# A change to a kernel

A Trainium2 kernel in raw Bass. Each change is traced through the code before it is run; then its result is given, and at the end why.

## The inputs

From the reference program:

~~~python
D_MODEL = 1024
BATCH = 1
SEQ = 512
DEPTH = 2
DEC_BATCH = 8
DEC_SEQ = 4
PAST_LEN = 1024
PAGE_SIZE = 128
W_CONV = D_MODEL // 4
W_POOL = D_MODEL // 4
W_ATTN = D_MODEL - W_CONV - W_POOL
N_HEADS = 8
HEAD_DIM = W_ATTN // N_HEADS
CONV_WIDTH = 3
POOL_WINDOWS = (2, 4, 8, 16)
POOL_GROUP = W_POOL // len(POOL_WINDOWS)
POOL_PREV = max(POOL_WINDOWS) - 1
IDX_HEADS = 8
IDX_DIM = 64
TOPK_MAX = 256
NUM_BUCKETS = 32
MAX_DISTANCE = 128
D_FF = ((8 * D_MODEL // 3 + 127) // 128) * 128
Q_BLOCK = 128
EPS = 1e-6
SPLITS = (W_CONV, W_CONV, W_CONV, W_POOL, W_ATTN, W_ATTN, W_ATTN, IDX_HEADS * IDX_DIM, IDX_DIM, IDX_HEADS)
D_IN = sum(SPLITS)
kernel_name = "hymba_conv_pool_dsa_macaron_step"
_drawn_inputs = setup_inputs
def setup_inputs(seed: int = 0) -> dict:
    key = jax.random.key(seed)
    ks = jax.random.split(key, 32)
    n_pages = PAST_LEN // PAGE_SIZE
    n_used = DEC_BATCH * n_pages
    n_phys = n_used + max(1, n_used // 4)
    f32 = jnp.float32
    def nrm(k, shape, scale=1.0):
        return jax.random.normal(k, shape, f32) * scale
    def gain(k, shape):
        return 1.0 + 0.01 * jax.random.normal(k, shape, f32)
    page_table = jax.random.permutation(ks[7], n_phys)[:n_used].reshape(DEC_BATCH, n_pages).astype(jnp.int32)
    return {
        'x_prompt': nrm(ks[0], (BATCH, SEQ, D_MODEL)),
        'x_sample': nrm(ks[1], (DEC_BATCH, DEC_SEQ, D_MODEL)),
        'cache_k': nrm(ks[2], (DEPTH, n_phys, PAGE_SIZE, N_HEADS, HEAD_DIM)),
        'cache_v': nrm(ks[3], (DEPTH, n_phys, PAGE_SIZE, N_HEADS, HEAD_DIM)),
        'cache_kidx': nrm(ks[4], (DEPTH, n_phys, PAGE_SIZE, IDX_DIM)),
        'state_conv': nrm(ks[5], (DEPTH, DEC_BATCH, CONV_WIDTH - 1, W_CONV)),
        'state_pool': nrm(ks[6], (DEPTH, DEC_BATCH, POOL_PREV, W_POOL)),
        'page_table': page_table,
        'norm_ffn1': gain(ks[8], (DEPTH, D_MODEL)),
        'ffn1_gate': nrm(ks[9], (DEPTH, D_MODEL, D_FF), D_MODEL ** -0.5),
        'ffn1_up': nrm(ks[10], (DEPTH, D_MODEL, D_FF), D_MODEL ** -0.5),
        'ffn1_down': nrm(ks[11], (DEPTH, D_FF, D_MODEL), D_FF ** -0.5),
        'norm_mix': gain(ks[12], (DEPTH, D_MODEL)),
        'w_in': nrm(ks[13], (DEPTH, D_MODEL, D_IN), D_MODEL ** -0.5),
        'conv_w': nrm(ks[14], (DEPTH, CONV_WIDTH, W_CONV), 0.5),
        'pool_w': nrm(ks[15], (DEPTH, len(POOL_WINDOWS), POOL_GROUP, POOL_GROUP), POOL_GROUP ** -0.5),
        'pool_scale': gain(ks[16], (DEPTH, W_POOL)),
        'w_o': nrm(ks[17], (DEPTH, D_MODEL, D_MODEL), D_MODEL ** -0.5),
        'norm_ffn2': gain(ks[18], (DEPTH, D_MODEL)),
        'ffn2_gate': nrm(ks[19], (DEPTH, D_MODEL, D_FF), D_MODEL ** -0.5),
        'ffn2_up': nrm(ks[20], (DEPTH, D_MODEL, D_FF), D_MODEL ** -0.5),
        'ffn2_down': nrm(ks[21], (DEPTH, D_FF, D_MODEL), D_FF ** -0.5),
        'rel_bias': nrm(ks[22], (NUM_BUCKETS, N_HEADS), 0.5),
        'norm_final': gain(ks[23], (D_MODEL,)),
    }
def setup_inputs(seed=0):
    import zlib
    import numpy as np
    out = dict(_drawn_inputs(seed))
    spreads = {}
    factors = {'norm_ffn1': 4.194,
     'norm_mix': 2.67,
     'pool_scale': 8.0,
     'norm_ffn2': 8.0,
     'norm_final': 5.796}
    for name, (base, spread) in spreads.items():
        noise = np.random.default_rng([zlib.crc32(name.encode()), seed]).standard_normal(out[name].shape)
        drawn = base * np.exp(spread * noise) if base else spread * noise
        out[name] = __import__('jax').numpy.asarray(drawn.astype(out[name].dtype))
    for name, factor in factors.items():
        out[name] = (out[name] * factor).astype(out[name].dtype)
    return out
~~~

## The kernel

This version passes the check below. Parts that the changes do not touch are left out, as marked.

~~~python
from contextlib import ExitStack
import numpy as np
import concourse.bass as bass
from concourse import mybir
F32 = mybir.dt.float32
F32R = mybir.dt.float32r
I32 = mybir.dt.int32
ACT = mybir.ActivationFunctionType
ALU = mybir.AluOpType
ds = bass.ds
P = 128
D, SEQ, DEPTH, DB, DT, PAST, PAGE = 1024, 512, 2, 8, 4, 1024, 128
DFF, NH, HD, IH, ID = 2816, 8, 64, 8, 64
WC, WP, WA = 256, 256, 512
NPG = PAST // PAGE
TOK = SEQ + DB * DT
HT = TOK // 2
KC = D // P
# ... lines 19 to 21 left out
LS = PAST + 8
# ... lines 23 to 29 left out
RAW_SLOTS, SPLIT_SLOTS = 3, 6
# ... lines 31 to 36 left out
NCONST = _n
NTD, NTP = LS + DT - 1, SEQ + P - 1
# ... lines 39 to 65 left out
def bucket_one_hots():
    dist = np.concatenate([PAST + DT - 1 - np.arange(NTD), SEQ - 1 - np.arange(NTP)])
# ... lines 68 to 82 left out
V_AT = {1: 0, 3: 1, 5: 2, 7: 3, 10: 4, 12: 5, 14: 6, 16: 7}
MIX += ['PL0']
for _n in range(18):
    MIX += [f'PL{_n + 1}'] * (_n < 15) + [f'PT{_n - 1}'] * (1 <= _n < 17) + [f'PO{_n - 2}'] * (_n >= 2) + ['SO0'] * (_n == 8)
MIX += ['SO1']
MIX += [f'WO{n}' for n in range(8)]
MIX_NO = {n: i for i, n in enumerate(MIX)}
assert len(MIX_NO) == len(MIX)
T_FFN = 1 + 4 + 12 * (FB - 1) + 8
T_MIX = len(MIX)
T_LAYER = 2 * T_FFN + T_MIX
T_START = 5 + 3
U_FFN, U_MIX = 6 * FB, 36
U_LAYER = 2 * U_FFN + U_MIX
X_LAYER = 8 * FB * 2 + 8
X_START = 5
# ... lines 99 to 105 stand in the diff
        sem_n = [0]
        def sem(name):
            sem_n[0] += 1
            return ctx.enter_context(nc.semaphore(name))
        base = 16512
        place = [base]
        def region(nbytes):
            at = place[0]
            place[0] += (nbytes + 31) // 32 * 32
            assert place[0] <= 229368, place[0]
            return at
        def at(name, shape, offset, dt=F32):
            return nc.alloc_sbuf_tensor_at(name, shape, dt, offset=offset)
        r_x, r_hhi, r_hlo = region(KC * TOK * 4), region(KC * TOK * 4), region(KC * TOK * 4)
        xT = at("xT", [P, KC, TOK], r_x)
        h_hi = at("h_hi", [P, KC, TOK], r_hhi, F32R)
        h_lo = at("h_lo", [P, KC, TOK], r_hlo, F32R)
# ... lines 123 to 125 left out
        strip = at("strip", [P, NH, SEQ], r_hhi)
# ... lines 127 to 132 left out
        yst = at("yst", [P, 2, D], r_cat)
# ... lines 134 to 144 left out
        w_hi = at("w_hi", [P, SPLIT_SLOTS, 1024], r_whi, F32R)
        w_lo = at("w_lo", [P, SPLIT_SLOTS, 1024], r_wlo, F32R)
        kpages = [kpages0, at("kpages1", [P, NPG, WA], r_wlo)]
        vpages = [at("vpages0", [P, NPG, WA], r_whi), at("vpages1", [P, NPG, WA], r_wlo), at("vpages2", [P, NPG, WA], r_hlo)]
        oh = at("oh", [32, NTD + NTP], r_whi)
# ... lines 150 to 170 left out
        tp_sb = at("tp_sb", [NH, NTP], r_pb + 2720)
# ... lines 172 to 179 left out
        cst = at("cst", [P, NCONST], region(NCONST * 4))
        rstd = at("rstd", [P, TOK], r_pb)
        vecs = at("vecs", [P, DEPTH * 32 + 8], region((DEPTH * 32 + 8) * 4))
# ... lines 183 to 191 left out
        rel_sb = at("rel_sb", [32, NH], region(32))
# ... lines 193 to 199 left out
        conv_st = at("conv_st", [6 * DB, 2, 2 * P], r_stage + 2304)
        ki_st = at("ki_st", [P, 5, ID], r_stage)
        C = lambda name, rows=P, n=None, off=0: cst[0:rows, CO[name] + off:CO[name] + off + (n or _CW[name])]
        ident = C('ident')
        halves = lambda ap: ap.rearrange("p (a b) -> p a b", a=2)
        WOFF = {1: 0, 2: 2 * P, 3: 5 * P}
        ps = ctx.enter_context(nc.psum_tensor("ps", [P, 8, 512], F32))
        pair = lambda p, rows=P, n=HT: ps[0:rows, 2 * p:2 * p + 2, 0:n]
        loaded = [sem(f"raw_loaded{r}") for r in range(RAW_SLOTS)]
        units_hi = sem("units_hi")
        units_split = sem("units_split")
        tiles = sem("tiles")
        x_updates = sem("x_updates")
        sq_done, ssum_done, rt_done, rstd_done = sem("sq_done"), sem("ssum_done"), sem("rt_done"), sem("rstd_done")
        normed_done, hhi_done, h_ready = sem("normed_done"), sem("hhi_done"), sem("h_ready")
        gained = sem("gained")
# ... lines 216 to 221 stand in the diff
        lv_done, st_loaded, pw_loaded, st_done = sem("lv_done"), sem("st_loaded"), sem("pw_loaded"), sem("st_done")
        z_done, wt_done, relu_done, iacc_done = sem("z_done"), sem("wt_done"), sem("relu_done"), sem("iacc_done")
        kidx_loaded = sem("kidx_loaded")
        kit_done, score_mm, srelu_done, sc_done = sem("kit_done"), sem("score_mm"), sem("srelu_done"), sem("sc_done")
        topk, masks_done = sem("topk_steps"), sem("masks_done")
        pool_chain = sem("pool_chain")
        ucx_done, d_done, qz_done = sem("ucx_done"), sem("d_done"), sem("qz_done")
        keys_padded = sem("keys_padded")
        tail_done, pm_done, kin_done, nat_done = sem("tail_done"), sem("pm_done"), sem("kin_done"), sem("nat_done")
        k_loaded = [[sem(f"k_loaded{b}_{hf}") for hf in range(2)] for b in range(2)]
        v_loaded = [sem(f"v_loaded{b}") for b in range(3)]
        keys_odd = sem("keys_odd_done")
        keys_done, logit_mm, lg_done, lgb_done = sem("keys_done"), sem("logit_mm"), sem("lg_done"), sem("lgb_done")
        slog_done, sexp_done, snorm_done = sem("slog_done"), sem("sexp_done"), sem("snorm_done")
        ptr_done, sout_mm, sout_done = sem("ptr_done"), sem("sout_mm"), sem("sout_done")
        own_done = sem("own_done")
        strip_loaded = sem("strip_loaded")
        plog_done, pexp_done, pnorm_done = sem("plog_done"), sem("pexp_done"), sem("pnorm_done")
        ppt_done, po_done = sem("ppt_done"), sem("po_done")
        cathi_done, cat_ready = sem("cathi_done"), sem("cat_ready")
        out_nat = [sem("out_nat0"), sem("out_nat1")]
        out_small, y_done = sem("out_small"), sem("y_done")
        s_y = [sem("out_y0"), sem("out_y1")]
        passed = {n: sem(f"passed_{n}") for n in ("sp", "act", "pool", "dve", "pe")}
# ... lines 246 to 252 left out
        def x0(l, ph):
            return l * X_LAYER + X_START + (0, 8 * FB, 8 * FB + 8, X_LAYER)[ph]
        def T(l, name):
            return tile0(l, 1) + MIX_NO[name] + 1
        def norm_no(l, ph):
            return l * 3 + ph
        TAIL = SEQ - 15
        NEWROWS = DB * DT
        rows_of = lambda t: P if t < 4 else NEWROWS
# ... lines 262 to 264 left out
        def _(sp):
            def load(l, ph, i, c, dst, src):
                hold(sp, "sp", units_split, unit0(l, ph) + 6 * i + c + 1)
                sp.dma_start(dst, src).then_inc(loaded[c % 3], 16)
# ... lines 269 to 274 left out
            def ffn(l, f):
                ph = 2 * f
                gate, up = (a[f'ffn{f + 1}_{n}'].rearrange("l (k p) f -> l p k f", p=P) for n in ('gate', 'up'))
                down = a[f'ffn{f + 1}_down']
                def gate_up(i, j, c0):
                    for n, w in enumerate((gate, gate, up, up)):
                        load(l, ph, j, c0 + n, k_rows(c0 + n), w[l, :, :, ds(i * 256 + P * (n % 2), P)])
                def down_rows(i, j, c0):
                    for m in range(2):
                        load(l, ph, j, c0 + m, raw[:, (c0 + m) % 3, :], down[l, ds(i * 256 + m * P, P), :])
                gate_up(0, 0, 0)
                if f == 0:
                    with sp.Fori(0, DB) as j:
                        gate_up(j + 1, j, 4)
                        hold(sp, "sp", tiles, tile0(l, 0) + 1)
                        index_pages(l, j, range(0, NPG // 2))
                        down_rows(j, j, 8)
                        index_pages(l, j, range(NPG // 2, NPG))
                with sp.Fori(0 if f else DB, FB - 1) as j:
# ... lines 294 to 300 stand in the diff
                for n, v in enumerate(('norm_ffn1', 'norm_mix', 'norm_ffn2')):
                    sp.dma_start(vrows[l * 32 + 8 * n:l * 32 + 8 * n + 8, :],
                                 a[v][l, :].rearrange("(c p) -> c p", p=P)).then_inc(s_in, 16)
                sp.dma_start(vrows[l * 32 + 24:l * 32 + 30, :],
                             a['conv_w'][l, :, :].rearrange("j (c p) -> (j c) p", p=P)).then_inc(s_in, 16)
                sp.dma_start(vrows[l * 32 + 30:l * 32 + 32, :],
                             a['pool_scale'][l, :].rearrange("(c p) -> c p", p=P)).then_inc(s_in, 16)
# ... lines 308 to 323 stand in the diff
            last_page = a['cache_k'].shape[1] - 1
            first_col = dict(QI=C_QI, CG=C_CG, XIN=C_XIN, BG=C_BG, U=C_U, Q=C_Q, K=C_K, V=C_V)
            def pages(l, b, pg0, n, dst, src, s):
                for pg in range(pg0, pg0 + n):
                    at_ = b * NPG + pg
                    page = sp.value_load(pt_sb[0:1, at_:at_ + 1], min_val=0, max_val=last_page)
                    sp.dma_start(dst[:, pg, :], src[l, page, :, :]).then_inc(s, 16)
            with sp.Fori(0, DEPTH) as l:
                ffn(l, 0)
                hold(sp, "sp", tiles, tile0(l, 0) + 1)
                sp.dma_start(srow[0:DB * 15, 0, :], a['state_pool'].rearrange("l b t c -> l (b t) c")[l, :, :]).then_inc(st_loaded, 16)
                sp.dma_start(srow[0:DB * 2, 1, :], a['state_conv'].rearrange("l b t c -> l (b t) c")[l, :, :]).then_inc(st_loaded, 16)
                for g in range(4):
                    r = 64 * (g % 2)
                    sp.dma_start(pw[r:r + 64, g // 2, r:r + 64], a['pool_w'][l, g, :, :]).then_inc(pw_loaded, 16)
                for c in range(4):
# ... lines 340 to 354 left out
                        hold(sp, "sp", tiles, T(l, f'KT{b - 2}_{2 * hf + 1}' if b >= 2 else 'V3'))
# ... lines 356 to 361 left out
                for t in range(5):
                    hold(sp, "sp", nat_done, l * 10 + 2 * t + 2)
                    for n, rows in (('k', kn_stage[:, t, :] if t < 4 else kn_last[:, :]), ('v', vn[0:rows_of(t), t, :])):
# ... lines 365 to 379 left out
                hold(sp, "sp", s_scr, 16)
                hold(sp, "sp", tiles, T(l, f'KT{DB - 2}_3'))
                for h in range(NH):
                    src = bass.AP(a['scratch'].tensor, h * P * NTP + P - 1, [[NTP - 1, P], [1, SEQ]])
                    sp.dma_start(strip[:, h, :], src).then_inc(strip_loaded, 16)
                for b in range(1, DB):
                    if b == 1:
                        hold(sp, "sp", tiles, T(l, f'KT{DB - 1}_3'))
# ... lines 388 to 392 left out
                hold(sp, "sp", tiles, T(l, 'PTN1'))
# ... lines 394 to 396 left out
            for t in range(5):
                sp.wait_ge(y_done, t + 1)
                dst = (a['y_prompt'][0, t * P:(t + 1) * P, :] if t < 4 else a['y_sample'].rearrange("b t d -> (b t) d"))
                sp.dma_start(dst, yst[0:rows_of(t), t % 2, :]).then_inc(s_y[t % 2], 16)
            sp.wait_ge(s_y[0], 48)
            sp.wait_ge(s_y[1], 32)
            sp.wait_ge(out_nat[0], DEPTH * 96)
            sp.wait_ge(out_nat[1], DEPTH * 64)
            sp.wait_ge(out_small, 16 + DEPTH * 16 * OUT_SMALL)
        @block.scalar
        def _(act):
# ... lines 408 to 411 left out
            def hi(l, ph, i, c, n=1024, slot_free=None):
                if slot_free is not None:
                    act.wait_ge(tiles, slot_free)
                act.wait_ge(loaded[c % 3], raw_loads(l, ph, i, c))
                act.activation(w_hi[:, c % 6, 0:n], raw[:, c % 3, 0:n], ACT.Copy).then_inc(units_hi, 1)
            AHEAD = 3
            def squares(k, xready, early=True, ahead=None):
                for c in range(KC):
                    act.wait_ge(x_updates, xready - (KC - 1 - c if early else 0))
                    if c >= 3:
                        act.wait_ge(ssum_done, k * (KC - 1) + c - 2)
                    slot = 1 + c % 2 if c else 0
                    act.activation(sq[:, slot, :], xT[:, c, :], ACT.Square).then_inc(sq_done, 1)
                    if ahead is not None and 4 <= c < 4 + AHEAD:
                        hi(ahead[0], ahead[1], 0, c - 4, ahead[2])
            def root(stats_done):
                act.wait_ge(tiles, stats_done)
                act.activation(halves(rstd[:, :]), pair(0), ACT.Sqrt, scale=1.0 / D, bias=epsb[:, 0:1]).then_inc(rt_done, 1)
            def split_h(l, ph):
                for c in range(KC):
                    act.wait_ge(normed_done, norm_no(l, ph) * KC + c + 1)
                    act.activation(h_hi[:, c, :], normed[:, c % 4, :], ACT.Copy,
# ... lines 434 to 437 left out
            def ffn(l, f):
# ... lines 439 to 441 left out
                if f == 0:
                    hi(l, ph, 0, 0)
                    hi(l, ph, 0, 1)
                split_h(l, ph)
                def silu_of(m, tile):
                    act.wait_ge(tiles, tile)
                    act.activation(halves(silu[:, m, :]), pair(m), ACT.Silu).then_inc(silu_done, 1)
                def act_high(i, down_done):
                    act.wait_ge(tiles, down_done)
                    for m in range(2):
                        act.wait_ge(gu_done, s0 + 2 * i + m + 1)
                        act.activation(act_hi[:, m, :], gated[:, m, :], ACT.Copy).then_inc(acthi_done, 1)
                for c in range(4):
                    if f == 0 or c + 2 >= AHEAD:
                        hi(l, ph, 0, c + 2)
                    if c < 2:
                        silu_of(c, t0 + 2 + c)
                act_high(0, t0 + 1)
                with act.Fori(0, FB - 1) as j:
                    for c in range(4, 10):
                        hi(l, ph, j, c + 2, slot_free=t0 + 12 * j + (-4, -3, 5, 5, 6, 7)[c - 4])
                        if c < 6:
                            act.wait_ge(gu_done, s0 + 2 * j + c - 3)
# ... lines 465 to 480 stand in the diff
                zdst = {'KI': ki[:, :], 'WI': wi[:, :]}
                for c in range(4):
                    zdst |= {f'QI{c}': qi[:, c, :], f'Q{c}': qT[:, c, :], f'K{c}': kT[:, c, :], f'V{c}': v_sb[:, c, :]}
                for j in range(2):
                    zdst |= {n + str(j): cz[:, q, :] for q, n in enumerate(('CG', 'XIN', 'BG', 'U'))}
                def z(name):
                    act.wait_ge(tiles, T(l, name))
                    act.activation(halves(zdst[name]), pair((Z_NO[name] + 2) % 4), ACT.Copy).then_inc(z_done, 1)
                def hi_m(c):
                    prev = c - 6
                    name = ('KI' if prev < 2 else Z_TILES[max(prev - 2, 1)] if prev < 28 else f'WO{prev - 28}')
                    hi(l, 1, 0, c, slot_free=T(l, name))
                def z_with_hi(first, last, ahead=4):
                    for n in range(first, last):
                        if n + ahead < 6:
                            hi(l, 1, 0, n + ahead)
# ... lines 497 to 503 stand in the diff
                    act.wait_ge(tiles, T(l, f'IS{n}'))
                    if n >= 2:
                        act.wait_ge(iacc_done, l * 27 + 2 * (n - 1))
                    act.activation(prelu[:, n % 2, :, 0:L], pair(2 + n % 2, P, L), ACT.Relu, scale=ID ** -0.5).then_inc(relu_done, 1)
                hold(act, "act", wt_done, l * 6 + 6)
                for b in range(DB):
                    act.wait_ge(tiles, T(l, f'KIT{b}'))
                    if b >= 2:
                        hold(act, "act", score_mm, l * DB + b - 1)
                    act.activation(kidxT[:, b % 2, 0:PAST].rearrange("p (a b) -> p a b", a=2), pair(2 + b % 2, ID, 512), ACT.Copy).then_inc(kit_done, 1)
                    act.activation(kidxT[:, b % 2, PAST:PAST + DT], ki[0:ID, SEQ + DT * b:SEQ + DT * (b + 1)], ACT.Copy).then_inc(kit_done, 1)
                    if b == 4:
                        act.wait_ge(score_mm, l * DB + 4)
                        act.activation(srelu[:, 0, :, :], ps[:, 0:3, 0:LT], ACT.Relu, scale=ID ** -0.5).then_inc(srelu_done, 1)
                act.wait_ge(score_mm, l * DB + DB)
                act.activation(srelu[:, 1, :, :], ps[:, 0:3, 0:LT], ACT.Relu, scale=ID ** -0.5).then_inc(srelu_done, 1)
                act.wait_ge(tiles, T(l, 'SC'))
                act.activation(work_s[:, :].rearrange("p (a b) -> p a b", a=3), ps[0:32, 4:7, 0:LT], ACT.Copy).then_inc(sc_done, 1)
                def tail_and_pooled(j):
# ... lines 523 to 527 left out
                    act.activation(halves(cat[:, 2 + j, :]), pair(1), ACT.Copy, scale=lv[:, POOL_SC + j:POOL_SC + j + 1]).then_inc(pm_done, 1)
# ... lines 529 to 540 left out
                for t in range(5):
                    act.wait_ge(tiles, T(l, f'NT{t}'))
                    bank = 2 * ((t + 1) % 4)
                    act.activation(kn_stage[:, t, :] if t < 4 else kn_last[:, :], ps[0:rows_of(t), bank, :], ACT.Copy).then_inc(nat_done, 1)
                    act.activation(vn[0:rows_of(t), t, :], ps[0:rows_of(t), bank + 1, :], ACT.Copy).then_inc(nat_done, 1)
# ... lines 546 to 561 left out
                for n in range(18):
# ... lines 563 to 572 left out
                    if 1 <= n < 17:
# ... lines 574 to 577 left out
                        act.activation(pTp[:, :, 0:L], pair(2, P, L), ACT.Copy).then_inc(ppt_done, 1)
                    if n == 16:
                        act.wait_ge(d_done, l * 2 + 2)
                        for c in range(4):
                            act.activation(h_hi[:, c, :], cat[:, c, :], ACT.Copy).then_inc(cathi_done, 1)
# ... lines 583 to 587 left out
                for c in range(4, KC):
                    act.activation(h_hi[:, c, :], cat[:, c, :], ACT.Copy).then_inc(cathi_done, 1)
                for n in range(3, 8):
                    hi_m(28 + n)
                squares(norm_no(l, 2), x0(l, 2), ahead=(l, 2, 1024))
                ffn(l, 1)
            root(T_START + DEPTH * T_LAYER + 1)
            for c in range(KC):
                act.wait_ge(normed_done, 3 * DEPTH * KC + c + 1)
                act.activation(yT[:, c, :], normed[:, c % 4, :], ACT.Copy, scale=vecs[:, DEPTH * 32 + c:DEPTH * 32 + c + 1]).then_inc(hhi_done, 1)
            for t in range(5):
                act.wait_ge(tiles, T_START + DEPTH * T_LAYER + 2 + t)
# ... lines 600 to 602 left out
                act.activation(yst[0:rows_of(t), t % 2, :].rearrange("p (a b) -> p a b", a=2), ps[0:rows_of(t), b0:b0 + 2, :], ACT.Copy).then_inc(y_done, 1)
        @block.gpsimd
        def _(pool):
            def lo(l, ph, i, c, n=1024):
                hold(pool, "pool", units_hi, unit0(l, ph) + 6 * i + c + 1)
                pool.tensor_tensor(w_lo[:, c % 6, 0:n], raw[:, c % 3, 0:n], w_hi[:, c % 6, 0:n].bitcast(F32), ALU.subtract).then_inc(units_split, 1)
            def low_odd(l, ph):
                k = norm_no(l, ph)
                for c in range(1, KC, 2):
                    hold(pool, "pool", gained, k * (KC // 2) + c // 2 + 1)
                    pool.tensor_tensor(h_lo[:, c, :], normed[:, c % 4, :], h_hi[:, c, :].bitcast(F32), ALU.subtract).then_inc(h_odd, 1)
# ... lines 614 to 623 left out
            pool.memset(pw[:, :, :], 0.0).then_inc(zeroed, 1)
            pool.wait_ge(tiles, T_START)
            pool.sem_inc(units_split, RAW_SLOTS)
            with pool.Fori(0, DEPTH) as l:
# ... lines 628 to 645 left out
                def conv_sum(j, part):
# ... lines 647 to 655 left out
                    hold(pool, "pool", s_scr, 16)
# ... lines 657 to 665 left out
                        else:
                            link(pool.tensor_tensor(w[:, 3:NPX], s[:, 3:NPX], s[:, 1:NPX - 2], ALU.add))
                            link(pool.tensor_tensor(s[:, 7:NPX], w[:, 7:NPX], w[:, 3:NPX - 4], ALU.add))
                            link(pool.tensor_tensor(w[64:P, 15:NPX], s[64:P, 15:NPX], s[64:P, 7:NPX - 8], ALU.add))
                        link(pool.tensor_copy(w[0:64, 15:NPX], s[0:64, 15:NPX]))
                        return
                    link(pool.memset(e[:, 0:15], 0.0))
                    link(pool.tensor_copy(ext_new[:, :, 0:15], new(states[:, j, 0:120], 15)))
                    link(pool.tensor_copy(e[:, 15:15 + SEQ], u[:, 0:SEQ]))
                    link(pool.tensor_copy(ext_new[:, :, 15:19], new(u[:, SEQ:TOK], DT)))
                    link(pool.tensor_tensor(s[:, 1:NPX], e[:, 1:NPX], e[:, 0:NPX - 1], ALU.add))
                def pool_diff(j):
                    u, (d, m, w) = cz[:, 3, :], pb
                    link(pool.tensor_scalar(m[:, 15:NPX], w[:, 15:NPX], cst[:, CO['rwin'] + j:CO['rwin'] + j + 1], None, ALU.mult))
                    link(pool.tensor_tensor(m[:, 15:31], w[:, 15:31], cst[:, CO['rcnt'] + 16 * j:CO['rcnt'] + 16 * j + 16], ALU.mult))
                    link(pool.tensor_tensor(d[:, 0:SEQ], m[:, 15:15 + SEQ], u[:, 0:SEQ], ALU.subtract))
# ... lines 682 to 688 stand in the diff
                lo(l, 1, 0, 14)
                conv_sum(0, 0)
                lo(l, 1, 0, 15)
                conv_sum(0, 1)
                lo(l, 1, 0, 16)
                windows(0, 0)
                lo(l, 1, 0, 17)
                hold(pool, "pool", units_split, unit0(l, 1) + 18 + RAW_SLOTS)
                windows(0, 1)
                lo(l, 1, 0, 18)
                pool_diff(0)
                lo(l, 1, 0, 19)
                for c in range(20, 28):
                    lo(l, 1, 0, c)
                hold(pool, "pool", units_split, unit0(l, 1) + 28 + RAW_SLOTS)
                conv_products(1)
# ... lines 705 to 707 left out
                for h in range(NH):
# ... lines 709 to 711 left out
                hold(pool, "pool", qz_done, (l + 1) * NH)
# ... lines 713 to 729 left out
        def _(dve):
            def add_square(k, c):
                dve.wait_ge(sq_done, k * KC + c + 1)
                if c > 1:
                    dve.wait_ge(ssum_done, k * (KC - 1) + c - 1)
                dve.tensor_tensor(sq[:, 0, :], sq[:, 0, :], sq[:, 1 + c % 2, :], ALU.add).then_inc(ssum_done, 1)
# ... lines 736 to 748 left out
            def low(l, ph, k, c):
                dve.wait_ge(hhi_done, k * KC + c + 1)
                dve.scalar_tensor_tensor(h_lo[:, c, :], normed[:, c % 4, :], lv[:, 8 * ph + c:8 * ph + c + 1],
                                         h_hi[:, c, :].bitcast(F32), ALU.mult, ALU.subtract).then_inc(h_ready, 1)
            def ffn(l, f):
                ph = 2 * f
                t0, s0, xb = tile0(l, ph), (l * 2 + f) * 2 * FB, x0(l, ph)
                norm((l, ph), norm_no(l, ph))
                def gate_up(i, tile, again):
                    for m in range(2):
# ... lines 759 to 762 left out
                        dve.tensor_tensor(halves(gated[:, m, :]), pair(2 + m), halves(silu[:, m, :]), ALU.mult).then_inc(gu_done, 1)
# ... lines 764 to 767 left out
                def add_down(i, tile, last=False):
                    for c in range(KC):
                        dve.wait_ge(x_updates, xb + 8 * i)
                        dve.wait_ge(tiles, tile + c)
                        dve.scalar_tensor_tensor(halves(xT[:, c, :]), pair(c % 4), 0.5, halves(xT[:, c, :]), ALU.mult, ALU.add).then_inc(x_updates, 1)
                        if last and c >= 2:
                            add_square(norm_no(l, ph + 1), c - 1)
                    if last:
                        add_square(norm_no(l, ph + 1), KC - 1)
                gate_up(0, t0 + 4, False)
                act_low(0)
                with dve.Fori(0, FB - 1) as j:
                    gate_up(j + 1, t0 + 12 * j + 8, True)
                    add_down(j, t0 + 12 * j + 10)
                    act_low(j + 1)
                add_down(FB - 1, t0 + T_FFN - 7, last=True)
            dve.memset(epsb[:, :], EPS).then_inc(zeroed, 1)
            dve.memset(relx[:, :, :], 0.0).then_inc(relx_done, 1)
            dve.wait_ge(s_in, 16 * S_IN)
            dve.wait_ge(relx_done, 1)
            for t in range(DT):
                for b in range(4):
                    dve.tensor_copy(relx[:, t, :].rearrange("p (b h t) -> p b h t", b=4, h=NH)[:, b, :, t], rel_sb[:, :]).then_inc(relx_done, 1)
            for t in range(5):
                dve.wait_ge(tiles, t + 1)
                r = rows_of(t)
                dve.tensor_copy(xT[:, :, t * P:t * P + r].rearrange("p (a c) n -> p a c n", a=2),
# ... lines 795 to 806 stand in the diff
                ffn(l, 0)
                norm((l, 1), norm_no(l, 1))
                dve.wait_ge(tiles, T(l, 'WT'))
                dve.tensor_scalar(wi_nat[:, :, :], ps[:, 0, 0:4 * P].rearrange("p (t r) -> p t r", t=4)[:, :, P - IH:P], IH ** -0.5, None, ALU.mult).then_inc(wt_done, 1)
                for g in range(2):
                    dve.tensor_tensor(wsel[:, g, :], ps[:, 1, 0:32], C('own_query', n=32, off=32 * g), ALU.mult).then_inc(wt_done, 1)
                q4 = qis[:, :, :].rearrange("p b (c e t) -> p b c e t", e=2, t=DT)
                for e in range(2):
                    for c in range(4):
                        src = (qi[0:ID, c, SEQ:TOK] if e == 0 else ps[0:ID, 1, 32 * (c + 1):32 * (c + 2)])
                        last = dve.tensor_copy(q4[:, :, c, e, :], src.rearrange("p (b t) -> p b t", t=DT))
                        if c == 3:
                            last.then_inc(wt_done, 1)
                dve.memset(kidxT[:, :, PAST + DT:LS], 0.0).then_inc(wt_done, 1)
                dve.wait_ge(wt_done, l * 6 + 6)
                for n in range(12):
# ... lines 823 to 873 left out
                def s_norm(g):
# ... lines 875 to 882 left out
                    new_p = lg[:, g, PAST:PAST + DT].unsqueeze(1).to_broadcast([P, DB, DT])
                    dve.tensor_tensor(pnew[:, :].rearrange("p (b t) -> p b t", t=DT), new_p,
                                      C('own_batch', n=32, off=32 * g).rearrange("p (b t) -> p b t", t=DT), ALU.mult).then_inc(snorm_done, 1)
                def s_transposed(g):
                    dve.wait_ge(tiles, T(l, f'PTR{g}'))
                    dve.tensor_copy(pTs[g][:, :, :].rearrange("p (a k) n -> p a (k n)", a=2), pair((2, 0)[g], P, 512)).then_inc(ptr_done, 1)
                    dve.wait_ge(tiles, T(l, f'PTN{g}'))
                    dve.tensor_copy(pTn[g][:, :], ps[0:32, (6, 2)[g], 0:P]).then_inc(ptr_done, 1)
                def s_own(g):
                    dve.wait_ge(sout_mm, l * DB + 4 * g + 4)
                    dve.tensor_tensor(o_own[:, :].rearrange("p (h d) -> p h d", h=NH), ps[:, 7, :].rearrange("p (h d) -> p h d", h=NH),
                                      C('own_head').unsqueeze(2).to_broadcast([P, NH, HD]), ALU.mult).then_inc(own_done, 1)
# ... lines 895 to 905 left out
                def p_logits(n):
                    qb, c = n // 4, n % 4
                    L = (qb + 1) * P
                    if n == 0:
                        hold(dve, "dve", strip_loaded, (l + 1) * 16 * NH)
# ... lines 911 to 914 left out
                    dve.scalar_tensor_tensor(probs[:, n % 2, :, 0:L], pair(n % 2, P, L), SCALE,
# ... lines 916 to 943 left out
                for c in range(KC):
                    dve.wait_ge(cathi_done, l * KC + c + 1)
                    dve.tensor_tensor(h_lo[:, c, :], cat[:, c, :], h_hi[:, c, :].bitcast(F32), ALU.subtract).then_inc(cat_ready, 1)
                for c in range(KC):
                    dve.wait_ge(tiles, T(l, f'WO{c}'))
                    dve.tensor_tensor(halves(xT[:, c, :]), pair(c % 4), halves(xT[:, c, :]), ALU.add).then_inc(x_updates, 1)
                    if c >= 2:
                        add_square(norm_no(l, 2), c - 1)
                add_square(norm_no(l, 2), KC - 1)
                ffn(l, 1)
            norm(None, 3 * DEPTH)
        @block.tensor
        def _(pe):
            ones = C('ones')
            def split_ready(l, ph, i, c):
                pe.wait_ge(units_split, unit0(l, ph) + 6 * i + c + 1 + RAW_SLOTS)
            def product(out, w0, w1, xh, xl, first, last):
                for w, x in ((w0, xh), (w0, xl), (w1, xh)):
                    for hf in range(2):
                        ins = pe.matmul(out[:, hf, :], w, x[:, HT * hf:HT * (hf + 1)],
                                        start=first and w is w0 and x is xh, stop=last and w is w1)
                return ins
            def h_chunk(before, k):
                pe.wait_ge(h_odd if k % 2 else h_ready, before // 2 + k // 2 + 1)
            def unit_tile(c, p, ks, wait_h=None, wait_cat=None, first=True, last=True):
                wh, wl = (w[:, c % 6, 0:P * len(ks)].rearrange("p (k n) -> p k n", k=len(ks)) for w in (w_hi, w_lo))
                for n, k in enumerate(ks):
                    if wait_h is not None:
                        h_chunk(wait_h, k)
                    if wait_cat is not None:
                        pe.wait_ge(cat_ready, wait_cat + k + 1)
                    ins = product(pair(p), wh[:, n, :], wl[:, n, :], h_hi[:, k, :], h_lo[:, k, :],
                                  first and n == 0, last and n == len(ks) - 1)
                return ins
            def stats(k):
                pe.wait_ge(ssum_done, (k + 1) * (KC - 1))
                for hf in range(2):
                    ins = pe.matmul(pair(0)[:, hf, :], ones, sq[:, 0, HT * hf:HT * (hf + 1)], start=True, stop=True)
                ins.then_inc(tiles, 1)
            def ffn(l, f):
                ph = 2 * f
                s0, xb, nh = (l * 2 + f) * 2 * FB, x0(l, ph), norm_no(l, ph) * KC
                stats(norm_no(l, ph))
                def gate_up(i, j, c0, again):
                    if not again:
                        split_ready(l, ph, j, 1)
                        for k in range(KC):
                            h_chunk(nh, k)
                            for p in range(2):
                                wh, wl = (w[:, p, P * k:P * (k + 1)] for w in (w_hi, w_lo))
                                ins = product(pair(p), wh, wl, h_hi[:, k, :], h_lo[:, k, :], k == 0, k == KC - 1)
                                if k == KC - 1:
                                    ins.then_inc(tiles, 1)
                    for p in range(0 if again else 2, 4):
                        split_ready(l, ph, j, c0 + p)
# ... lines 999 to 1001 left out
                        unit_tile(c0 + p, p, range(KC)).then_inc(tiles, 1)
                def down(i, j, c0, final):
                    split_ready(l, ph, j, c0 + 1)
                    pe.wait_ge(act_ready, s0 + 2 * i + 2)
                    for c in range(KC):
                        p = c % 4
                        if c >= 4 or final:
                            pe.wait_ge(x_updates, xb + 8 * i + c - 3)
                        else:
                            pe.wait_ge(silu_done if p < 2 else gu_done, s0 + 2 * i + 3 + p % 2)
                        for m in range(2):
                            wh, wl = (w[:, (c0 + m) % 6, c * P:(c + 1) * P] for w in (w_hi, w_lo))
                            ins = product(pair(p), wh, wl, act_hi[:, m, :], act_lo[:, m, :], m == 0, m == 1)
                        ins.then_inc(tiles, 1)
                gate_up(0, 0, 0, False)
                with pe.Fori(0, FB - 1) as j:
# ... lines 1018 to 1024 stand in the diff
                if t == 4:
                    pe.wait_ge(x_updates, 1)
                for c in range(KC):
# ... lines 1028 to 1033 stand in the diff
            pe.wait_ge(x_updates, 3)
            pe.matmul(ps[0:NH, 4, :], rel_sb[:, :], oh[:, NTD:NTD + 512], start=True, stop=True)
            pe.matmul(ps[0:NH, 5, 0:NTP - 512], rel_sb[:, :], oh[:, NTD + 512:NTD + NTP], start=True, stop=True).then_inc(tiles, 1)
            pe.wait_ge(x_updates, 5)
            pe.wait_ge(zeroed, 3)
            pe.wait_ge(relx_done, 1 + 4 * DT)
            for b in range(3):
                for t in range(DT):
                    ins = pe.matmul(ps[:, b, 0:LT], relx[:, t, :], oh[:, DT - 1 - t + LT * b:DT - 1 - t + LT * (b + 1)], start=t == 0, stop=t == DT - 1)
            ins.then_inc(tiles, 1)
            with pe.Fori(0, DEPTH) as l:
                ffn(l, 0)
                stats(norm_no(l, 1))
                hold(pe, "pe", st_loaded, (l + 1) * 32)
                for j in range(2):
# ... lines 1049 to 1060 stand in the diff
                for n in range(2, 6):
                    if n == 3:
                        pe.wait_ge(st_done, l + 1)
                    if n >= 4:
                        pe.wait_ge(z_done, l * 26 + n - 3)
                    z(n)
                hold(pe, "pe", z_done, l * 26 + 6)
                for t in range(4):
                    pe.transpose(ps[:, 0, P * t:P * (t + 1)], wi[:, P * t:P * (t + 1)], ident)
                pe.matmul(ps[:, 1, 0:NEWROWS], C('head_of'), wi[:, SEQ:TOK], start=True, stop=True)
                for c in range(4):
                    ins = pe.matmul(ps[0:ID, 1, 32 * (c + 1):32 * (c + 2)], ident[64:P, 64:P], qi[64:P, c, SEQ:TOK], start=True, stop=True)
                ins.then_inc(tiles, 1)
                for n in range(12):
                    qb, c, L = 1 + n // 4, n % 4, (2 + n // 4) * P
                    if n >= 2:
# ... lines 1077 to 1111 left out
                def pool_product(j):
                    hold(pe, "pe", pw_loaded, (l + 1) * 64)
                    hold(pe, "pe", d_done, l * 2 + j + 1)
                    for hf in range(2):
                        ins = pe.matmul(pair(1)[:, hf, :], pw[:, j, :], pb[0][:, HT * hf:HT * (hf + 1)], start=True, stop=True)
# ... lines 1117 to 1135 left out
                for t in range(5):
                    r = rows_of(t)
                    ins = pe.transpose(ps[0:r, 0, ID * t:ID * (t + 1)], ki[0:ID, P * t:P * t + r], ident[0:ID, 0:ID])
                ins.then_inc(tiles, 1)
                for t in range(5):
                    r, bank = rows_of(t), 2 * ((t + 1) % 4)
# ... lines 1142 to 1145 left out
                    for q, src in enumerate((kT, v_sb)):
                        for c in range(4):
                            ins = pe.transpose(ps[0:r, bank + q, P * c:P * (c + 1)], src[:, c, P * t:P * t + r], ident)
# ... lines 1149 to 1164 left out
                def logits(b):
                    if b == 0:
                        hold(pe, "pe", qz_done, (l + 1) * NH)
# ... lines 1168 to 1220 left out
                def prompt_logits(n):
# ... lines 1222 to 1224 left out
                    for e in range(2):
                        r = slice(64 * e, 64 * e + 64)
                        ins = pe.matmul(pair(n % 2, P, L)[:, e, :], qT[r, c, qb * P:(qb + 1) * P], kT[r, c, 0:L], start=True, stop=True)
# ... lines 1228 to 1258 left out
                for n in range(8):
                    split_ready(l, 1, 0, 28 + n)
                    if n >= 4:
                        pe.wait_ge(x_updates, x0(l, 1) + n - 3)
                    unit_tile(28 + n, n % 4, range(KC), wait_cat=None if n else l * KC).then_inc(tiles, 1)
                ffn(l, 1)
            stats(3 * DEPTH)
            pe.wait_ge(hhi_done, (3 * DEPTH + 1) * KC)
            for t in range(5):
                r = rows_of(t)
# ... lines 1269 to 1273 left out
_INS = ['x_prompt', 'x_sample', 'cache_k', 'cache_v', 'cache_kidx', 'state_conv', 'state_pool', 'page_table',
        'norm_ffn1', 'ffn1_gate', 'ffn1_up', 'ffn1_down', 'norm_mix', 'w_in', 'conv_w', 'pool_w', 'pool_scale', 'w_o',
        'norm_ffn2', 'ffn2_gate', 'ffn2_up', 'ffn2_down', 'rel_bias', 'norm_final']
_OUTS = [('y_prompt', (1, SEQ, D)), ('y_sample', (DB, DT, D)),
         ('k_prompt', (DEPTH, 1, SEQ, NH, HD)), ('v_prompt', (DEPTH, 1, SEQ, NH, HD)), ('kidx_prompt', (DEPTH, 1, SEQ, ID)),
         ('conv_prompt', (DEPTH, 1, 2, WC)), ('pool_prompt', (DEPTH, 1, 15, WP)),
         ('k_sample', (DEPTH, DB, DT, NH, HD)), ('v_sample', (DEPTH, DB, DT, NH, HD)), ('kidx_sample', (DEPTH, DB, DT, ID)),
         ('conv_sample', (DEPTH, DB, 2, WC)), ('pool_sample', (DEPTH, DB, 15, WP))]
def kernel(**inputs):
# ... lines 1283 to 1287 left out
    given['consts'] = shape_constants()
    given['onehots'] = bucket_one_hots()
    for name, v in given.items():
        arrays[f"in_{name}"] = v
        aps[name] = nc.dram_tensor(f"in_{name}", v.shape, mybir.dt.from_np(v.dtype), kind="ExternalInput").ap()
    for name, shape in _OUTS:
        aps[name] = nc.dram_tensor(f"out_{name}", shape, F32, kind="ExternalOutput").ap()
    aps['scratch'] = nc.dram_tensor("bias_by_distance", (NH, P, NTP), F32, kind="Internal").ap()
# ... lines 1296 to 1298 left out
~~~

## The check

Each version is built for the chip and then run in the instruction-level simulator with its race detector on. The run must end, and the outputs must be finite and agree with the reference within bounds. A version can fail by a data race, a semaphore race, a deadlock, NaN or inf, wrong values, a read of memory that it has not written, or a refusal by the build. The simulator fills memory that was never written with NaN and refuses most reads of bytes that still belong to an earlier tile.

## Change 1, to the kernel above

~~~diff
--- before.py
+++ after.py
@@ -99,7 +99,7 @@
 TOPK_STEPS = 16 * 6 + 32 * 2
 POOL_CHAIN = 43
 OUT_SMALL = 10
-S_IN = 4 + 5 * DEPTH
+S_IN = 3 + 5 * DEPTH
 def trunk(nc, a):
     ctx = ExitStack()
     with ctx:
@@ -216,6 +216,7 @@
         h_odd = sem("h_odd_ready")
         silu_done, gu_done = sem("silu_done"), sem("gu_done")
         acthi_done, act_ready = sem("acthi_done"), sem("act_ready")
+        s_cst = sem("constants_loaded")
         s_in, s_oh, s_scr = sem("start_loads"), sem("onehots_loaded"), sem("bias_scratch")
         s_xrow = [sem("xrow0"), sem("xrow1")]
         zeroed, relx_done, tp_done = sem("zeroed"), sem("relx_done"), sem("tp_done")
@@ -294,7 +295,15 @@
                     gate_up(j + 1, j, 4)
                     down_rows(j, j, 8)
                 down_rows(FB - 1, 0, U_FFN - 2)
-            sp.dma_start(cst[:, :], a['consts']).then_inc(s_in, 16)
+            def x_rows(t):
+                if t >= 2:
+                    sp.wait_ge(tiles, t - 1)
+                src = (a['x_prompt'][0, t * P:(t + 1) * P, :] if t < 4
+                       else a['x_sample'].rearrange("b t d -> (b t) d"))
+                sp.dma_start(yst[0:rows_of(t), t % 2, :], src).then_inc(s_xrow[t % 2], 16)
+            sp.dma_start(cst[:, :], a['consts']).then_inc(s_cst, 16)
+            x_rows(0)
+            x_rows(1)
             sp.dma_start(rel_sb[:, :], a['rel_bias']).then_inc(s_in, 16)
             sp.dma_start(pt_sb[0:1, :], a['page_table'].rearrange("(o b) n -> o (b n)", o=1)).then_inc(s_in, 16)
             for l in range(DEPTH):
@@ -308,16 +317,10 @@
             sp.dma_start(vrows[DEPTH * 32:DEPTH * 32 + 8, :],
                          a['norm_final'].rearrange("(c p) -> c p", p=P)).then_inc(s_in, 16)
             sp.dma_start(oh[:, :], a['onehots']).then_inc(s_oh, 16)
+            for t in range(2, 5):
+                x_rows(t)
             sp.dma_start(a['pool_sample'].rearrange("l b t c -> (l b) t c")[:, 0:11, :],
                          a['state_pool'].rearrange("l b t c -> (l b) t c")[:, DT:15, :]).then_inc(out_small, 16)
-            for t in range(5):
-                if t >= 2:
-                    sp.wait_ge(tiles, t - 1)
-                src = (a['x_prompt'][0, t * P:(t + 1) * P, :] if t < 4
-                       else a['x_sample'].rearrange("b t d -> (b t) d"))
-                sp.dma_start(yst[0:rows_of(t), t % 2, :], src).then_inc(s_xrow[t % 2], 16)
-            sp.wait_ge(tp_done, 2)
-            sp.dma_start(a['scratch'], tp_sb[:, :].unsqueeze(1).to_broadcast([NH, P, NTP])).then_inc(s_scr, 16)
             w_in = a['w_in'].rearrange("l (k p) f -> l p k f", p=P)
             w_o = a['w_o'].rearrange("l (k p) f -> l p k f", p=P)
             ck, cv = (a[n].rearrange("l n p h d -> l n p (h d)") for n in ('cache_k', 'cache_v'))
@@ -465,16 +468,19 @@
                             silu_of(c - 4, t0 + 12 * j + c + 2)
                     act_high(j + 1, t0 + 12 * j + 17)
                 squares(norm_no(l, ph + 1), x0(l, ph + 1), ahead=None if f else (l, 1, 512))
+            squares(0, X_START, early=False)
             act.wait_ge(tiles, 7)
             act.activation(tp_sb[:, 0:512], ps[0:NH, 4, :], ACT.Copy).then_inc(tp_done, 1)
             act.activation(tp_sb[:, 512:NTP], ps[0:NH, 5, 0:NTP - 512], ACT.Copy).then_inc(tp_done, 1)
+            act.wait_ge(tp_done, 2)
+            act.dma_start(a['scratch'], tp_sb[:, :].unsqueeze(1).to_broadcast([NH, P, NTP])).then_inc(s_scr, 16)
             act.wait_ge(zeroed, 4)
-            squares(0, X_START, early=False)
             act.wait_ge(tiles, T_START)
             with act.Fori(0, DEPTH) as l:
                 act.wait_ge(lv_done, l + 1)
                 ffn(l, 0)
                 root(T(l, 'STATS'))
+                hi(l, 1, 0, 3, 512)
                 act.wait_ge(tiles, T(l, 'ST'))
                 act.activation(states[:, :, :], ps[:, 2:4, 0:136], ACT.Copy).then_inc(st_done, 1)
                 split_h(l, 1)
@@ -497,7 +503,6 @@
                         else:
                             hi_m(n + ahead)
                         z(Z_TILES[n])
-                hi(l, 1, 0, 3, 512)
                 z_with_hi(0, 6)
                 for n in range(12):
                     L = (2 + n // 4) * P
@@ -682,7 +687,7 @@
                     pool.tensor_tensor(new(d[:, SEQ:TOK], DT), new(m[:, 15 + SEQ:NPX], 19)[:, :, 15:19], new(u[:, SEQ:TOK], DT), ALU.subtract).then_inc(d_done, 1)
                     hold(pool, "pool", d_done, l * 2 + j + 1)
                 for c in range(14):
-                    if c == 2:
+                    if c == 4:
                         low_odd(l, 1)
                     lo(l, 1, 0, c, 512 if c < 4 else 1024)
                 conv_products(0)
@@ -795,12 +800,12 @@
                                 ps[:, 2 * (t % 4):2 * (t % 4) + 2, :].rearrange("p a (c n) -> p a c n", n=P)[:, :, :, 0:r]).then_inc(x_updates, 1)
             dve.wait_ge(tiles, 6)
             dve.tensor_copy(vecs[:, :], ps[:, 2, 0:DEPTH * 32 + 8]).then_inc(zeroed, 1)
+            for c in range(1, KC):
+                add_square(0, c)
             dve.wait_ge(tiles, 8)
             dve.tensor_copy(bias_s[:, :].rearrange("p (a b) -> p a b", a=3), ps[:, 0:3, 0:LT]).then_inc(zeroed, 1)
             dve.sem_inc(topk, 3)
             dve.wait_ge(zeroed, 4)
-            for c in range(1, KC):
-                add_square(0, c)
             with dve.Fori(0, DEPTH) as l:
                 dve.tensor_copy(lv[:, :], vecs[:, ds(l * 32, 32)]).then_inc(lv_done, 1)
                 hold(dve, "dve", lv_done, l + 1)
@@ -1018,7 +1023,7 @@
                     gate_up(j + 1, j, 4, True)
                     down(j, j, 8, False)
                 down(FB - 1, 0, U_FFN - 2, True)
-            pe.wait_ge(s_in, 16 * S_IN)
+            pe.wait_ge(s_cst, 16)
             for t in range(5):
                 r = rows_of(t)
                 pe.wait_ge(s_xrow[t % 2], 16 * (t // 2 + 1))
@@ -1028,6 +1033,7 @@
                     ins = pe.transpose(ps[:, 2 * (t % 4) + c // 4, P * (c % 4):P * (c % 4) + r], yst[0:r, t % 2, c * P:(c + 1) * P], ident[0:r, 0:r])
                 ins.then_inc(tiles, 1)
             nv = DEPTH * 32 + 8
+            pe.wait_ge(s_in, 16 * S_IN)
             pe.wait_ge(x_updates, 2)
             pe.transpose(ps[:, 2, 0:nv], vrows[0:nv, :], ident[0:nv, 0:nv]).then_inc(tiles, 1)
             pe.wait_ge(s_oh, 16)
@@ -1049,12 +1055,16 @@
                     pe.transpose(ps[:, 2 + j, 0:120], srow[0:120, 0, j * P:(j + 1) * P], ident[0:120, 0:120])
                     ins = pe.transpose(ps[:, 2 + j, 120:136], srow[0:16, 1, j * P:(j + 1) * P], ident[0:16, 0:16])
                 ins.then_inc(tiles, 1)
-                for n in range(2):
-                    for q in range(2):
-                        split_ready(l, 1, 0, 2 * n + q)
-                        ins = unit_tile(2 * n + q, 2 + n, range(4 * q, 4 * q + 4), wait_h=norm_no(l, 1) * KC if n == 0 else None,
-                                        first=q == 0, last=q == 1)
-                    ins.then_inc(tiles, 1)
+                for q in range(2):
+                    split_ready(l, 1, 0, 2 + q)
+                    for m in range(4):
+                        k = 4 * q + m
+                        h_chunk(norm_no(l, 1) * KC, k)
+                        for n in range(2):
+                            wh, wl = (w[:, 2 * n + q, P * m:P * (m + 1)] for w in (w_hi, w_lo))
+                            ins = product(pair(2 + n), wh, wl, h_hi[:, k, :], h_lo[:, k, :], k == 0, k == KC - 1)
+                            if k == KC - 1:
+                                ins.then_inc(tiles, 1)
                 def z(n):
                     split_ready(l, 1, 0, n + 2)
                     unit_tile(n + 2, (n + 2) % 4, range(KC)).then_inc(tiles, 1)
~~~

### Trace

1. Hunks in order.
- `S_IN` goes from 4 to 3 plus `5 * DEPTH`; a new semaphore `s_cst` is made.
- SP: `cst` load counted on `s_cst`; `x_rows(t)` into `yst` moved early for t = 0, 1, and before the `pool_sample` copy for t = 2..4; the scratch DMA leaves SP.
- ACT: `squares(0, X_START, early=False)` moves ahead of the two `tp_sb` copies; the scratch DMA is issued here; `hi(l, 1, 0, 3, 512)` moves to just after `root(T(l, 'STATS'))`.
- Pool: `low_odd(l, 1)` runs at c == 4 instead of c == 2.
- DVE: the seven `add_square(0, c)` move ahead of the `bias_s` copy from banks 0 to 2.
- PE: waits `s_cst` before the x transposes and `s_in` before the `vrows` transpose; the KI and WI tiles are interleaved over k in pairs 2 and 3.

2. Does the `s_in` total agree? Loads left on it: `rel_sb`, `pt_sb`, `norm_final` make 3; per layer three norms, `conv_w` and `pool_scale` make 5. With DEPTH 2 that is 13, so `16 * S_IN` = 208, the full total. PE reads `ident` after `s_cst >= 16`, the whole count of one DMA. DVE first reads `cst` long after `tiles` was raised by PE work that followed `s_cst`. Closed for the printed readers; Pool lines 614 to 623 are left out.

3. Are the `yst` slots reused safely? t = 2 writes slot 0 after `tiles >= 1`, t = 3 slot 1 after 2, t = 4 slot 0 after 3. PE waits 16, 16, 32, 32, 48 on the two `s_xrow` semaphores. Each waits for a full count with no second transfer of that slot in flight. SP blocks on tile 1 only after issuing all `s_in` loads and `s_oh`, so the DVE wait for 208 and PE's later waits can be met. Closed by `if t >= 2: sp.wait_ge(tiles, t - 1)`.

4. Scratch DMA on ACT. The source is `tp_sb` in SBUF and the target DRAM, a plain copy, which the Trainium skill's DMA page allows from ACT. `act.wait_ge(tp_done, 2)` follows both copies, so the DMA does not read them early. Readers still wait for `s_scr` 16. Could `squares` overwrite `tp_sb`? `squares` writes `sq`, whose address is left out; it is now written before `tp_sb` rather than after. Previously `squares` had no order with the SP DMA reading `tp_sb`, so an overlap would already have been a race there. Whether `sq` shares bytes with `vrows`, `oh` or `relx`, which PE may now still be reading, is in lines left out.

5. Do the moved start steps deadlock? ACT `squares(0)` waits `x_updates >= 5`, given by five DVE copies after tiles 1 to 5. DVE then waits tile 6 and copies `vecs`, so `zeroed` can reach 3 with the `pw` and `epsb` memsets. `add_square(0, 1)` needs `sq_done` 2, and square c = 3 needs `ssum_done` 1, c = 7 needs 5. PE's tiles 7 and 8 need `x_updates`, `zeroed` 3 and `relx_done`, none of which depends on the ACT copies of `tp_sb`. No cycle.

6. Which orderings did the moved blocks carry? PE's tile 8 writes banks 0, 1, 2 in `for b in range(3)` and raises `tiles` to 8. DVE then reads them:
`dve.wait_ge(tiles, 8)`
`dve.tensor_copy(bias_s..., ps[:, 0:3, 0:LT])`.
The next PE work is `with pe.Fori(0, DEPTH) as l: ffn(l, 0)`, whose first instruction comes from `stats(norm_no(l, 0))`: with k = 0 it is `pe.wait_ge(ssum_done, 7)`, then two matmuls into `pair(0)`, that is `ps[0:128, 0:2, 0:272]`, banks 0 and 1.
Before the change DVE issued the `bias_s` copy, raised `zeroed`, waited `zeroed >= 4`, then ran the seven `add_square`. So `ssum_done` 7 implied that banks 0 to 2 had been read.
After the change the seven increments come first: c = 1 gives 1, c = 4 gives 4, c = 7 gives 7, and only then comes the wait for tile 8 and the copy.

7. Does anything else hold PE back until `bias_s` is copied? Its copy increments `zeroed` to 4. The waiters are `act.wait_ge(zeroed, 4)` and `dve.wait_ge(zeroed, 4)`; PE waits only for `zeroed >= 3`, before tile 8. In `ffn`, between tile 8 and the stats matmul, the printed lines contain just `ph`, `s0`, `xb`, `nh` and `stats`. The remaining path would run through `ssum_done`, and its producers are now the DVE adds before the copy and, behind them, ACT squares issued before ACT's `zeroed` wait. Neither follows the copy.
Two schedules: if the adds finish before tile 8, PE passes `ssum_done >= 7` at once and writes banks 0 and 1 right behind tile 8, while DVE is just released by `tiles >= 8`. If the adds finish after tile 8, the seventh completion releases PE's stats matmuls and DVE moves on to the copy together. In both, a PE write and a DVE read of banks 0 and 1 over all partitions have no order. The Trainium skill's PSUM page requires a semaphore guard per bank and quadrant, since the hardware does not arbitrate. The suspicion stands.

8. Same question for `tp_sb`'s source, banks 4 and 5: ACT now reads them after `squares`, so `ssum_done` 7 no longer covers that read. PE's first write to `pair(2)` comes after `h_chunk` waits for normalised chunks, which need `rstd` from ACT's `root`, later in ACT's stream than the copies. The split body is partly left out, but the printed chain through `rt_done` appears to close this one.

9. Mixer hunk. Could ACT `hi` of unit 3 stall? Its raw slot 0 is refilled after `units_split` reports unit 0 split, which Pool does at c = 0 independently of `low_odd`. Slot 3 of `w_hi` was last read by gate and up tiles, before STATS, which `root` waited for. Pool splits units 2 and 3 and only then runs `low_odd`, and both high parts are issued before `split_h`. No cycle.

10. PE interleave. q = 0 waits for unit 2, covering 0 to 2; q = 1 waits for unit 3. Index `2 * n + q` gives slots 0, 2 then 1, 3; the chunk is P*m. Starts fall at k = 0 and stops at k = 7 in each of pairs 2 and 3, separate banks, so the groups do not clear each other's bits. `tiles` rises for KI then WI. The `states` read uses banks 2 and 3, untouched. Closed by `pair(2 + n)`.

11. Weighing: the start of the first layer is met well before the mixer. The missing order between `bias_s`'s read of banks 0 and 1 and the `stats` write exists on every schedule, and it comes from moving `add_square` above the copy. It could also corrupt values, but the detector should report the unordered pair first. The forecast is a data race in PSUM at the first `stats`; the left-out placement of `sq` can only add another.

Verdict before the run: it fails with a data race (chance of passing: 4 in 100).

### Result

The version failed with a data race.

~~~text
PsumBankConflict: PSUM bank conflict (core 0): DVE READ(ps) and the earlier PE WRITE(ps) both use PSUM bank 0, partitions 0-31, and nothing orders them: the earlier instruction is PE instruction #56 and engine DVE is only synchronized with PE instructions through #55.
Prior Instruction I-7114 :  PE Matmult wait:S[ssum_done]>=R[PE_tmp_7111] out=[dt.float32@ps_set:[[4096, 128], [1, 272]]] in=[dt.float32@sq_60_set:[[1632, 128], [1, 272]], dt.float32@cst_106_set+128:[[962, 128], [1, 128]]] start_tensor_calc=True stop_tensor_calc=True tile_size=(128, 128) tile_position=(0, 0) 
Current Instruction I-5530 : DVE TensorCopy wait:S[tiles]>=8 out=[dt.float32@bias_s_105_set:[[1032, 128], [1, 1032]]] in=[dt.float32@ps_set:[[4096, 128], [512, 3], [1, 344]]]  update:S[zeroed]++1
Prior Instruction Traceback:
  File 
~~~

## Trying a fix

Steps 6 and 7 found it: I-7114 is the first `stats` matmul, waiting on `ssum_done`; I-5530 is the `bias_s` copy, waiting on `tiles` 8. PE must see that read finished; `zeroed` 4 says so, and waiting there keeps all adds early.

~~~diff
--- before.py
+++ after.py
@@ -1048,4 +1048,5 @@
                     ins = pe.matmul(ps[:, b, 0:LT], relx[:, t, :], oh[:, DT - 1 - t + LT * b:DT - 1 - t + LT * (b + 1)], start=t == 0, stop=t == DT - 1)
             ins.then_inc(tiles, 1)
+            pe.wait_ge(zeroed, 4)
             with pe.Fori(0, DEPTH) as l:
                 ffn(l, 0)
~~~

`zeroed` totals four: two memsets, `vecs` and `bias_s`, so the wait orders all reads of banks 0 to 2 before `stats`. DVE needs only tile 8 and squares that ACT issues before its own `zeroed` wait, so no cycle appears. Banks 4 and 5 stay covered through `root`. The remaining risk is a hidden fault in the mixer interleave, the moved unit 3 split, or a left-out buffer placement; the printed counts there agree, so a pass is likely. Chance of passing: 87 in 100.

The patched version passed the check.

The pass confirms the missing order and the count of `zeroed`; the patched version was not run on a chip. The patch cures the fault and keeps every hunk, giving up only the start of `stats` before the `bias_s` copy. No hunk was run alone.

## Why change 1 failed

The deciding rule is in the Trainium skill's PSUM page: two engines must be kept apart by semaphore per bank and quadrant, since the hardware does not arbitrate. Before the change, DVE's own `dve.wait_ge(zeroed, 4)` stood ahead of the adds, so the last of them vouched for the copy. A chip could raise `PSUM_COLLISION` or copy wrong bias values (not run).

The trace in hindsight. Steps 6 and 7 decided it and hold. One statement in step 9 is false: slot 3 of `w_hi` was last read not by gate and up tiles but by the last `down(j, j, 8, False)` of the loop, whose slots `(c0 + m) % 6` are 2 and 3, while the loop's gate and up tiles use slots 4, 5, 0 and 1. That read also precedes STATS, so the conclusion of step 9 holds. Step 2 left Pool's omitted start lines open, step 4 the placement of `sq`, and step 8 leaned on a partly left-out `split_h` and norm body. The patched version adds one PE wait and passes, which settles these doubts for the check. The mixer interleave of steps 9 and 10 stays in place in that version and passes with it, though it was not run alone.

To carry over. When work that raises a semaphore is moved ahead of a PSUM read on the same engine, list every wait on that semaphore and check whether a later access to those banks by another engine, such as a PE write, relied on it to cover the read.
